# TensorE mixing of attention heads in pairs, with the waits in mix, scores and attend rearranged

A Trainium2 kernel in raw Bass, reviewed for correctness before it was run.

## The reference

~~~python
import math
import jax, jax.numpy as jnp
from jax import lax
import numpy as np
D_MODEL = 1024
BATCH = 1
SEQ = 256
DEPTH = 2
HEAD_DIM = 64
BRANCH_WIDTH = D_MODEL // 2
MIX_WIDTH = 2 * BRANCH_WIDTH
IN_WIDTH = 4 * MIX_WIDTH
N_HEADS_A = BRANCH_WIDTH // (2 * HEAD_DIM)
N_HEADS_B = BRANCH_WIDTH // HEAD_DIM
N_HEADS_C = BRANCH_WIDTH // HEAD_DIM
N_HEADS_D = BRANCH_WIDTH // HEAD_DIM
DIL_PAIRS = ((128, 1), (512, 4), (2048, 16))
MOBA_BLOCK = 256
MOBA_TOPK = 3
MOBA_CHUNK = 32
Q_BLOCK = 128
N_EVEN = (DEPTH + 1) // 2
N_ODD = DEPTH // 2
EPS = 1e-6
NEG_INF = -1e30
kernel_name = 'hybrid_diff_dilated_moba_stickbreak'
def rms_norm(x, w):
    xf = x.astype(jnp.float32)
    y = xf * lax.rsqrt(jnp.mean(xf * xf, axis=-1, keepdims=True) + EPS)
    return (y * w.astype(jnp.float32)).astype(x.dtype)
def alibi_slopes(n):
    return jnp.asarray(np.array([2.0 ** (-8.0 * (h + 1) / n) for h in range(n)], np.float32))
def split_heads(t, n):
    b, s, _ = t.shape
    return t.reshape(b, s, n, -1).transpose(0, 2, 1, 3)
def merge_heads(t):
    b, h, s, d = t.shape
    return t.transpose(0, 2, 1, 3).reshape(b, s, h * d)
def unblock(o):
    nb, b, h, blk, d = o.shape
    return o.transpose(1, 2, 0, 3, 4).reshape(b, h, nb * blk, d)
def diff_attention(q, k, v, q_norm, k_norm, lam, subln, lambda_init):
    b, s, _ = q.shape
    h = N_HEADS_A
    q = rms_norm(q.reshape(b, s, h, 2, HEAD_DIM), q_norm).transpose(0, 2, 3, 1, 4)
    k = rms_norm(k.reshape(b, s, h, 2, HEAD_DIM), k_norm).transpose(0, 2, 3, 1, 4)
    v = split_heads(v, h)
    lam = lam.astype(jnp.float32)
    lam_full = jnp.exp(jnp.sum(lam[0] * lam[1])) - jnp.exp(jnp.sum(lam[2] * lam[3])) + lambda_init
    slopes = alibi_slopes(h)
    scale = HEAD_DIM ** -0.5
    nb = s // Q_BLOCK
    kpos = jnp.arange(s)
    qb = q.reshape(b, h, 2, nb, Q_BLOCK, HEAD_DIM).transpose(3, 0, 1, 2, 4, 5)
    def block(args):
        qblk, i = args
        qpos = i * Q_BLOCK + jnp.arange(Q_BLOCK)
        dist = (qpos[:, None] - kpos[None, :]).astype(jnp.float32)
        bias = jnp.where(dist >= 0, -slopes[:, None, None] * dist, NEG_INF)
        sc = jnp.einsum('bhmqd,bhmkd->bhmqk', qblk, k).astype(jnp.float32) * scale + bias[None, :, None]
        p = jax.nn.softmax(sc, axis=-1)
        attn = p[:, :, 0] - lam_full * p[:, :, 1]
        return jnp.einsum('bhqk,bhkd->bhqd', attn.astype(v.dtype), v)
    o = unblock(lax.map(block, (qb, jnp.arange(nb))))
    o = rms_norm(o, subln) * (1.0 - lambda_init)
    return merge_heads(o)
def dilated_attention(q, k, v, q_norm, k_norm):
    b, s, _ = q.shape
    h = N_HEADS_B
    q = rms_norm(split_heads(q, h), q_norm)
    k = rms_norm(split_heads(k, h), k_norm)
    v = split_heads(v, h)
    slopes = alibi_slopes(h)
    scale = HEAD_DIM ** -0.5
    nb = s // Q_BLOCK
    qb = q.reshape(b, h, nb, Q_BLOCK, HEAD_DIM).transpose(2, 0, 1, 3, 4)
    def block(args):
        qblk, i = args
        qpos = i * Q_BLOCK + jnp.arange(Q_BLOCK)
        maxes, denoms, outs = [], [], []
        for window, dilation in DIL_PAIRS:
            offs = jnp.arange(window // dilation + 1) * dilation
            kidx = qpos[:, None] - offs[None, :]
            valid = kidx >= 0
            kidx = jnp.maximum(kidx, 0)
            kg = jnp.take(k, kidx, axis=2)
            vg = jnp.take(v, kidx, axis=2)
            sc = jnp.einsum('bhqd,bhqwd->bhqw', qblk, kg).astype(jnp.float32) * scale
            sc = sc - slopes[:, None, None] * offs.astype(jnp.float32)
            sc = jnp.where(valid, sc, NEG_INF)
            m = jnp.max(sc, axis=-1, keepdims=True)
            e = jnp.exp(sc - m)
            l = jnp.sum(e, axis=-1, keepdims=True)
            outs.append(jnp.einsum('bhqw,bhqwd->bhqd', (e / l).astype(v.dtype), vg).astype(jnp.float32))
            maxes.append(m)
            denoms.append(l)
        m_all = jnp.stack(maxes)
        wts = jnp.stack(denoms) * jnp.exp(m_all - jnp.max(m_all, axis=0))
        o = jnp.sum(wts * jnp.stack(outs), axis=0) / jnp.sum(wts, axis=0)
        return o.astype(v.dtype)
    return merge_heads(unblock(lax.map(block, (qb, jnp.arange(nb)))))
def moba_attention(q, k, v, q_norm, k_norm):
    b, s, _ = q.shape
    h = N_HEADS_C
    q = rms_norm(split_heads(q, h), q_norm)
    k = rms_norm(split_heads(k, h), k_norm)
    v = split_heads(v, h)
    nkb = -(-s // MOBA_BLOCK)
    pad = nkb * MOBA_BLOCK - s
    k_blk = jnp.pad(k, ((0, 0), (0, 0), (0, pad), (0, 0))).reshape(b, h, nkb, MOBA_BLOCK, HEAD_DIM)
    v_blk = jnp.pad(v, ((0, 0), (0, 0), (0, pad), (0, 0))).reshape(b, h, nkb, MOBA_BLOCK, HEAD_DIM)
    k_mean = jnp.mean(k_blk.astype(jnp.float32), axis=3)
    n_sel = min(MOBA_TOPK, nkb)
    n_keys = n_sel * MOBA_BLOCK
    slopes = alibi_slopes(h)
    scale = HEAD_DIM ** -0.5
    nc = s // MOBA_CHUNK
    qc = q.reshape(b, h, nc, MOBA_CHUNK, HEAD_DIM).transpose(2, 0, 1, 3, 4)
    offs = jnp.arange(MOBA_BLOCK)
    blk_ids = jnp.arange(nkb)
    bi = jnp.arange(b)[:, None, None, None]
    hi = jnp.arange(h)[None, :, None, None]
    def chunk(args):
        qblk, i = args
        qpos = i * MOBA_CHUNK + jnp.arange(MOBA_CHUNK)
        own = (i * MOBA_CHUNK) // MOBA_BLOCK
        gate = jnp.einsum('bhqd,bhnd->bhqn', qblk.astype(jnp.float32), k_mean)
        gate = jnp.where(blk_ids < own, gate, NEG_INF)
        _, sel = lax.top_k(gate, n_sel)
        sel_valid = jnp.repeat(jnp.arange(n_sel) < own, MOBA_BLOCK)
        kg = k_blk[bi, hi, sel].reshape(b, h, MOBA_CHUNK, n_keys, HEAD_DIM)
        vg = v_blk[bi, hi, sel].reshape(b, h, MOBA_CHUNK, n_keys, HEAD_DIM)
        kpos_sel = (sel[..., None] * MOBA_BLOCK + offs).reshape(b, h, MOBA_CHUNK, n_keys)
        dist_sel = (qpos[:, None] - kpos_sel).astype(jnp.float32)
        sc_sel = jnp.einsum('bhqd,bhqnd->bhqn', qblk, kg).astype(jnp.float32) * scale - slopes[:, None, None] * dist_sel
        sc_sel = jnp.where(sel_valid, sc_sel, NEG_INF)
        k_own = lax.dynamic_index_in_dim(k_blk, own, axis=2, keepdims=False)
        v_own = lax.dynamic_index_in_dim(v_blk, own, axis=2, keepdims=False)
        dist_own = (qpos[:, None] - (own * MOBA_BLOCK + offs)[None, :]).astype(jnp.float32)
        sc_own = jnp.einsum('bhqd,bhkd->bhqk', qblk, k_own).astype(jnp.float32) * scale - slopes[:, None, None] * dist_own
        sc_own = jnp.where(dist_own >= 0, sc_own, NEG_INF)
        p = jax.nn.softmax(jnp.concatenate([sc_sel, sc_own], axis=-1), axis=-1).astype(v.dtype)
        return (jnp.einsum('bhqn,bhqnd->bhqd', p[..., :n_keys], vg)
                + jnp.einsum('bhqk,bhkd->bhqd', p[..., n_keys:], v_own))
    return merge_heads(unblock(lax.map(chunk, (qc, jnp.arange(nc)))))
def stick_breaking_attention(q, k, v):
    b, s, _ = q.shape
    h = N_HEADS_D
    q = split_heads(q, h)
    k = split_heads(k, h)
    v = split_heads(v, h)
    scale = HEAD_DIM ** -0.5
    nb = s // Q_BLOCK
    kpos = jnp.arange(s)
    qb = q.reshape(b, h, nb, Q_BLOCK, HEAD_DIM).transpose(2, 0, 1, 3, 4)
    def block(args):
        qblk, i = args
        qpos = i * Q_BLOCK + jnp.arange(Q_BLOCK)
        strict = kpos[None, :] < qpos[:, None]
        z = jnp.einsum('bhqd,bhkd->bhqk', qblk, k).astype(jnp.float32) * scale
        log_keep = jnp.where(strict, jax.nn.log_sigmoid(-z), 0.0)
        log_a = jax.nn.log_sigmoid(z) + lax.cumsum(log_keep, axis=3, reverse=True) - log_keep
        a = jnp.where(strict, jnp.exp(log_a), 0.0)
        return jnp.einsum('bhqk,bhkd->bhqd', a.astype(v.dtype), v)
    return merge_heads(unblock(lax.map(block, (qb, jnp.arange(nb)))))
def setup_inputs(seed: int = 0) -> dict:
    key = jax.random.key(seed)
    ks = jax.random.split(key, 15)
    f32 = jnp.float32
    def nrm(k, shape, sd):
        return jax.random.normal(k, shape, f32) * sd
    return {
        'x': nrm(ks[0], (BATCH, SEQ, D_MODEL), 1.0),
        'c': nrm(ks[1], (BATCH, D_MODEL), 1.0),
        'norm_w': 1.0 + nrm(ks[2], (DEPTH, D_MODEL), 0.02),
        'w_mod': nrm(ks[3], (DEPTH, D_MODEL, 3 * D_MODEL), 0.5 * D_MODEL ** -0.5),
        'b_mod': nrm(ks[4], (DEPTH, 3 * D_MODEL), 0.02),
        'w_in': nrm(ks[5], (DEPTH, D_MODEL, IN_WIDTH), D_MODEL ** -0.5),
        'w_out': nrm(ks[6], (DEPTH, MIX_WIDTH, D_MODEL), MIX_WIDTH ** -0.5),
        'a_q_norm': 1.0 + nrm(ks[7], (N_EVEN, HEAD_DIM), 0.02),
        'a_k_norm': 1.0 + nrm(ks[8], (N_EVEN, HEAD_DIM), 0.02),
        'a_lambda': nrm(ks[9], (N_EVEN, 4, HEAD_DIM), 0.1),
        'a_subln': 1.0 + nrm(ks[10], (N_EVEN, 2 * HEAD_DIM), 0.02),
        'b_q_norm': 1.0 + nrm(ks[11], (N_EVEN, HEAD_DIM), 0.02),
        'b_k_norm': 1.0 + nrm(ks[12], (N_EVEN, HEAD_DIM), 0.02),
        'c_q_norm': 1.0 + nrm(ks[13], (N_ODD, HEAD_DIM), 0.02),
        'c_k_norm': 1.0 + nrm(ks[14], (N_ODD, HEAD_DIM), 0.02),
    }
def reference(x, c, norm_w, w_mod, b_mod, w_in, w_out, a_q_norm, a_k_norm, a_lambda, a_subln,
              b_q_norm, b_k_norm, c_q_norm, c_k_norm):
    c_act = jax.nn.silu(c)
    for layer in range(DEPTH):
        mod = c_act @ w_mod[layer] + b_mod[layer]
        shift, scale, gate = jnp.split(mod, 3, axis=-1)
        hdn = rms_norm(x, norm_w[layer]) * (1.0 + scale[:, None, :]) + shift[:, None, :]
        q1, k1, v1, g1, q2, k2, v2, g2 = jnp.split(hdn @ w_in[layer], 8, axis=-1)
        j = layer // 2
        if layer % 2 == 0:
            lambda_init = 0.8 - 0.6 * math.exp(-0.3 * layer)
            y1 = diff_attention(q1, k1, v1, a_q_norm[j], a_k_norm[j], a_lambda[j], a_subln[j], lambda_init)
            y2 = dilated_attention(q2, k2, v2, b_q_norm[j], b_k_norm[j])
        else:
            y1 = moba_attention(q1, k1, v1, c_q_norm[j], c_k_norm[j])
            y2 = stick_breaking_attention(q2, k2, v2)
        y = jnp.concatenate([y1 * jax.nn.silu(g1), y2 * jax.nn.silu(g2)], axis=-1) @ w_out[layer]
        x = x + gate[:, None, :] * y
    return x
_drawn_inputs = setup_inputs
def setup_inputs(seed=0):
    import zlib
    import numpy as np
    out = dict(_drawn_inputs(seed))
    spreads = {}
    factors = {'norm_w': 8.0,
     'b_mod': 3.503,
     'a_q_norm': 8.0,
     'a_k_norm': 8.0,
     'a_lambda': 8.0,
     'a_subln': 8.0,
     'b_q_norm': 8.0,
     'b_k_norm': 8.0,
     'c_q_norm': 8.0,
     'c_k_norm': 8.0}
    for name, (base, spread) in spreads.items():
        noise = np.random.default_rng([zlib.crc32(name.encode()), seed]).standard_normal(out[name].shape)
        drawn = base * np.exp(spread * noise) if base else spread * noise
        out[name] = __import__('jax').numpy.asarray(drawn.astype(out[name].dtype))
    for name, factor in factors.items():
        out[name] = (out[name] * factor).astype(out[name].dtype)
    return out
~~~

## The kernel before

This version passed the check below.

Parts that the change does not touch are left out, as marked.

~~~python
import math
from contextlib import ExitStack
import concourse.bass as bass
from concourse import mybir
F32 = mybir.dt.float32
F32R = mybir.dt.float32r
BF16 = mybir.dt.bfloat16
ALU = mybir.AluOpType
ACT = mybir.ActivationFunctionType
P = 128
D = 1024
S = 256
LAYERS = 2
KB = D // P
HD = 64
EPS = 1e-6
SCALE = HD ** -0.5
MASKED = 1e30
LAMBDA_INIT = 0.8 - 0.6 * math.exp(-0.3 * 0)
CHUNK = 512
UNIT = 256
KH = KB // 2
RAW = 6
PIECES = 3
AHEAD = 2
MAPW = 384
IN_UNITS = 16
UNITS = 20
SLOTS = 2 * UNITS
CHUNKS = UNITS // 2
ORDER = (1, 0, 2, 5, 4, 6, 3, 7)
K1, Q1, V1, K2, Q2, V2, G1, G2 = range(8)
FIRST_MAP = (11, 23)
FIRST_D = 21
TURN_LAG, PV_LAG = 2, 3
TRI_LAG, PV_LAG_D = 2, 3
MAPS = 24
TURNED = 20
GATE_AT = (26, 28, 30, 32)
SUBLN_AT = (24, 26)
MOD_AT = {(0, 2 + 3 * g // 2): divmod(g, 4) for g in range(24)}
MOD_AT.update({(1, 4 + 2 * g): divmod(24 + g, 4) for g in range(8)})
MOD_SUM_LAG = 2
MOD_SUM_AT = {(layer, h + MOD_SUM_LAG): i for (layer, h), (i, step) in MOD_AT.items() if step == 3}
MOD_PE = (3, 7)
R_C, R_NORM, R_BMOD = 0, KB, KB + LAYERS * KB
R_QK = R_BMOD + LAYERS * 3 * KB
R_SUBLN = R_QK + 6
ROWS = R_SUBLN + 1
C_ID, C_MEAN, C_HEAD, C_MEAN128, C_TRI, C_NEG = (P * i for i in range(6))
C_DIST, C_CAUSAL, C_DIL = (P * 6 + S * i for i in range(3))
C_LATE = 2 * P
CONSTS = P * 6 + S * 3
V_A, V_B, V_GATE = 0, 2 * KB, 4 * KB
V_QK = 6 * KB
V_SUBLN = V_QK + 6
V_CACT = V_SUBLN + 1
V_TMP = V_CACT + KB
V_LAM = V_TMP + 8
V_EPS = V_LAM + 8
V_N = V_EPS + 2
# ... lines 62 to 65 left out
def lo_first(layer, h):
    return h >= 2 * IN_UNITS or h % 2 == 1 and h < 24
def stored_at(h):
    return [h - (SLOTS - 4)] if SLOTS - 4 <= h < SLOTS - 1 else []
def done(n):
    return SLOTS * (n // UNITS) + next(h for h in range(SLOTS) if work(h) == (n % UNITS, 1)) + 1
def maps_at(layer, h, lag=0):
    out = []
# ... lines 74 to 80 left out
def head_of(layer, m):
    if layer == 0 and m < 8:
        return m // 2 if m % 2 else None
    return m - 4 if layer == 0 else 12 + m
def normed(layer, u):
# ... lines 86 to 96 left out
NORMS = norms()
def norm_at(layer, h):
    return [(j, kind, i) for j, (la, hh, kind, i) in enumerate(NORMS) if (la, hh) == (layer, h)]
def freed_by_vector(n):
    u = n % UNITS
    return u // 2 in (G1, G2) or u >= IN_UNITS
def frees(n, vector):
    return sum(freed_by_vector(i) == vector for i in range(n + 1))
SQUARED = [sum(kind != "rms" for _, _, kind, _ in NORMS[:j + 1]) for j in range(len(NORMS))]
UNIT_NORMS = [j for j, (_, _, kind, _) in enumerate(NORMS) if kind == "unit"]
# ... lines 107 to 112 left out
def program(nc, x, w_mod, w_in, w_out, a_lambda, vectors, consts, out):
    with ExitStack() as ctx:
        def sb(name, shape, dt=F32):
            return ctx.enter_context(nc.sbuf_tensor(name, shape, dt))
        def bank(name):
            return ctx.enter_context(nc.psum_tensor(name, [P, 512], F32))
        def sem(name):
            return ctx.enter_context(nc.semaphore(name))
# ... lines 121 to 131 left out
        qT = sb("qT", [P, 2, 4, S])
        val = sb("val", [P, 2, 2, CHUNK])
        n_raw = sb("n_raw", [P, 2, 512])
        n_sq = sb("n_sq", [P, 512])
        part_hi = sb("part_hi", [P, 2 * MAPW], F32R)
        part_lo = sb("part_lo", [P, 2 * MAPW], F32R)
        exact = sb("exact", [P, 4, P], F32R)
        n_y0 = sb("n_y0", [P, 512])
        n_t = sb("n_t", [P, 512])
        logits = sb("logits", [P, 2, 512])
        probs = sb("probs", [P, 3, 512])
        probsT = sb("probsT", [P, 2, 512])
        bias = sb("bias", [P, 2, S])
        lam = logits[:, 0, 0:4 * HD].rearrange("p (i d) -> p i d", i=4)
        acc_v = sb("acc_v", [P, CHUNK])
        acc_g = sb("acc_g", [P, 2, CHUNK])
# ... lines 148 to 158 left out
        sq_hi, sq_lo = part_hi[:, 0:512], part_lo[:, 0:512]
        sp_hi, sp_lo = ([t[:, i * MAPW:(i + 1) * MAPW] for i in range(2)] for t in (part_hi, part_lo))
        x_tok = y[:, :, :].rearrange("p a b -> p (a b)").rearrange("p (t f) -> p t f", t=2)
        out_tok = x_tok
# ... lines 163 to 165 left out
        turned = score[2]
        mixed = bank("mixed")
        final = score + [mixed]
        small = bank("small")
        def bank_of(n):
            u = n % UNITS
            return sumsq if u == IN_UNITS + 1 else proj[u % 2 if u < IN_UNITS + 2 else u - IN_UNITS - 2]
        raw_full = [sem(f"raw_full{i}") for i in range(RAW)]
# ... lines 174 to 190 left out
        half_done = sem("half_done")
        free_act, free_dve = sem("free_act"), sem("free_dve")
        xsq, xsum = sem("xsq"), sem("xsum")
        x_rms, x_normed = sem("x_rms"), sem("x_normed")
# ... lines 195 to 202 left out
        turn_ok, probsT_ok = sem("turn_ok"), sem("probsT_ok")
        pv_ok, y_raw = sem("pv_ok"), sem("y_raw")
        d_abs, d_exp, d_ln, d_sp = (sem(n) for n in ("d_abs", "d_exp", "d_ln", "d_sp"))
        sp_full_hi, sp_ok, d_tri, d_a = (sem(n) for n in ("sp_full_hi", "sp_ok", "d_tri", "d_a"))
        y_ok, y_hi_ok, y_lo_ok = sem("y_ok"), sem("y_hi_ok"), sem("y_lo_ok")
        out_T, out_ok, stored = sem("out_T"), sem("out_ok"), sem("stored")
# ... lines 209 to 236 left out
        def _(sp):
# ... lines 238 to 255 left out
            sp.dma_start(rows[:, :], vectors).then_inc(vec_in, 16)
            sp.dma_start(lam, a_lambda.rearrange("a i d -> a (i d)").broadcast_to([P, 4 * HD])
                         .rearrange("p (i d) -> p i d", i=4)).then_inc(lam_in, 16)
            sp.dma_start(cst[:, 0:C_LATE], consts[:, 0:C_LATE]).then_inc(cst_in, 16)
# ... lines 260 to 270 left out
        def _(act):
# ... lines 272 to 297 left out
            def take_unit(layer, u):
                n = UNITS * layer + u
                group, part = u // 2, u % 2
                b = proj[n % 2]
                act.wait_ge(half_done, done(n))
                if normed(layer, u):
                    r = UNIT_NORMS.index(norm_of[layer, u])
                    if r >= 2:
                        act.wait_ge(norm_ok, UNIT_NORMS[r - 2] + 1)
                    nc.scalar.activation(n_raw[:, r % 2, :], b[:, :], ACT.Copy).then_inc(free_act, 1)
                elif group in (V1, V2):
                    nc.scalar.activation(val[:, int(group == V2), :, part * UNIT:(part + 1) * UNIT],
                                         b[:, :].rearrange("p (t n) -> p t n", t=2), ACT.Copy).then_inc(free_act, 1)
                elif group == K2:
                    nc.scalar.activation(kT[:, 1, 2 * part:2 * part + 2, :],
                                         b[:, :].rearrange("p (a s) -> p a s", a=2), ACT.Copy).then_inc(free_act, 1)
                elif group == Q2:
                    nc.scalar.activation(qT[:, 1, 2 * part:2 * part + 2, :],
                                         b[:, :].rearrange("p (a s) -> p a s", a=2), ACT.Copy,
                                         scale=SCALE).then_inc(free_act, 1)
                else:
                    i = 2 * (group - G1) + part
# ... lines 320 to 331 left out
            def square_x(layer, i):
                if layer:
                    act.wait_ge(free_dve, frees(UNITS * layer - 4 + i, True))
                    act.wait_ge(y_ok, 4 * layer)
                else:
                    act.wait_ge(xT_ok, i + 1)
                nc.scalar.activation(gates[:, 2 * i:2 * i + 2, :], xT[:, 2 * i:2 * i + 2, :], ACT.Square).then_inc(xsq, 1)
            def square_hi(layer, j, kind, i):
                if j > 1:
                    act.wait_ge(ssq_ok, j)
                if kind == "unit":
                    act.wait_ge(free_act, frees(UNITS * layer + i, False))
                    src = n_raw[:, UNIT_NORMS.index(j) % 2, :]
                else:
                    act.wait_ge(y_raw, 2 * i + 2)
                    src = y[:, 2 * i:2 * i + 2, :].rearrange("p a s -> p (a s)")
                nc.scalar.activation(sq_hi, src, ACT.Square).then_inc(sq_hi_ok, 1)
# ... lines 349 to 354 left out
            for layer in range(LAYERS):
# ... lines 356 to 365 left out
                for h in range(SLOTS):
# ... lines 367 to 380 left out
                    for m in maps_at(layer, h, TURN_LAG):
                        t = head_of(layer, m)
                        if t is not None:
                            act.wait_ge(turn_ok, t + 1)
                            if t >= 2:
                                act.wait_ge(pv_ok, t - 1)
                            nc.scalar.activation(probsT[:, t % 2, 0:MAPW], turned[:, 0:MAPW], ACT.Copy).then_inc(probsT_ok, 1)
                    for m in maps_at(layer, h, PV_LAG):
                        t = head_of(layer, m)
                        if t is not None and (layer == 0 and m < 8 or m % 2):
                            blk = m // 2
                            act.wait_ge(pv_ok, t + 1)
                            nc.scalar.activation(y[:, blk, :], mixed[:, 0:S], ACT.Copy).then_inc(y_raw, 1)
                    for m in sticks_at(layer, h, TRI_LAG):
                        act.wait_ge(d_tri, m + 1)
                        act.wait_ge(pv_ok, TURNED + m - 1)
                        nc.scalar.activation(probsT[:, m % 2, 0:MAPW], score[m % 3][:, 0:MAPW], ACT.Exp).then_inc(d_a, 1)
                    for m in sticks_at(layer, h, PV_LAG_D):
                        if m % 2:
                            act.wait_ge(pv_ok, TURNED + m + 1)
                            nc.scalar.activation(y[:, 4 + m // 2, :], mixed[:, 0:S], ACT.Copy).then_inc(y_raw, 1)
                    for m in maps_at(layer, h):
                        M = 16 * layer + m
# ... lines 404 to 406 left out
                        if M >= 3:
                            act.wait_ge(turn_ok, turned_by((M - 3) // 16, (M - 3) % 16))
                        for tile, cs in enumerate((slice(0, P), slice(P, MAPW))):
                            i = nc.scalar.activation(probs[:, M % 3, cs], logits[:, M % 2, cs], ACT.Exp, scale=-1.0,
                                                     bias=stat[:, M % 2, tile:tile + 1],
                                                     accum_out=stat[:, M % 2, 2 + tile:3 + tile])
                        i.then_inc(exp_ok, 1)
                    for m in sticks_at(layer, h):
# ... lines 415 to 417 left out
                        else:
                            act.wait_ge(prob_ok, MAPS)
                        nc.scalar.activation(logits[:, m % 2, 0:MAPW], score[m % 3][:, 0:MAPW], ACT.Abs).then_inc(d_abs, 1)
                        act.wait_ge(d_abs, m + 1)
                        nc.scalar.activation(logits[:, m % 2, 0:MAPW], logits[:, m % 2, 0:MAPW], ACT.Exp, scale=-1.0).then_inc(d_exp, 1)
                        act.wait_ge(d_exp, m + 1)
                        nc.scalar.activation(logits[:, m % 2, 0:MAPW], logits[:, m % 2, 0:MAPW], ACT.Ln, bias=1.0).then_inc(d_ln, 1)
                    if layer < LAYERS - 1 and h > 2 * IN_UNITS and work(h - 1)[1]:
                        square_x(layer + 1, work(h - 1)[0] - IN_UNITS)
# ... lines 427 to 435 left out
        def _(dve):
# ... lines 437 to 448 left out
            for i in range(2):
                j = nc.vector.tensor_tensor_reduce(out=n_t[:, 0:HD], in0=lam[:, 2 * i, :], in1=lam[:, 2 * i + 1, :],
                                                   scale=1.0, scalar=0.0, op0=ALU.mult, op1=ALU.add,
                                                   accum_out=col(V_LAM + i))
# ... lines 453 to 482 left out
            def split_lo(piece):
                dve.wait_ge(hi_done, piece + 1)
                nc.vector.tensor_tensor(w_lo[:, piece % PIECES, :, :], raw_piece(piece),
                                        w_hi[:, piece % PIECES, :, :], ALU.subtract).then_inc(lo_done, 1)
            def refine(j, width, signal=None):
                dve.wait_ge(y0_sq, j + 1)
                nc.vector.scalar_tensor_tensor(out=n_t[:, 0:width], in0=sumsq[:, 0:width], scalar=EPS,
                                               in1=n_t[:, 0:width], op0=ALU.add, op1=ALU.mult).then_inc(nt_ok, 1)
                dve.wait_ge(nt_ok, j + 1)
                i = nc.vector.scalar_tensor_tensor(out=n_t[:, 0:width], in0=n_t[:, 0:width], scalar=-3.0,
                                                   in1=n_y0[:, 0:width], op0=ALU.add, op1=ALU.mult)
                if signal is None:
                    link(i)
                else:
                    i.then_inc(signal, 1)
            dve.wait_ge(vec_c, 2)
            for i in range(4):
                acc = acc_g[:, i % 2, :]
                if i >= 2:
                    dve.wait_ge(mod_T, i - 1)
                blocks = [k for k in range(KB) if k not in MOD_PE]
                for k in blocks:
                    if k % KH == 0:
# ... lines 506 to 517 left out
                    if i == 3 and k == KH - 2:
                        dve.wait_ge(mod_T, 2)
                        take_scale(0, mixed[:, 0:KB]).then_inc(scale_ok, 1)
                if i == 1:
                    refine(0, S, x_rms)
# ... lines 523 to 526 left out
            def norm_unit(j, layer, u):
                refine(j, 512)
                r = UNIT_NORMS.index(j)
                grp, part = u // 6, u % 2
                is_k = u // 2 in (K1, K2)
                w = V_QK + 4 * layer + 2 * grp + is_k
                to = kT if is_k else qT
                nc.vector.scalar_tensor_tensor(
                    out=to[:, grp, 2 * part:2 * part + 2, :],
                    in0=n_raw[:, r % 2, :].rearrange("p (a s) -> p a s", a=2), scalar=col(w),
                    in1=n_t[:, :].rearrange("p (a s) -> p a s", a=2), op0=ALU.mult, op1=ALU.mult).then_inc(norm_ok, 1)
# ... lines 538 to 542 left out
            for layer in range(LAYERS):
# ... lines 544 to 562 left out
                for h in range(SLOTS):
                    u = h // 2
                    n = UNITS * layer + u
                    for j, kind, i in norm_at(layer, h - 1) if h else []:
                        if kind == "unit":
# ... lines 568 to 572 left out
                    if h % 2 == 0 and 2 * G1 < u <= IN_UNITS:
# ... lines 574 to 576 left out
                        nc.vector.tensor_tensor(g, proj[(n - 1) % 2][:, :].rearrange("p (a s) -> p a s", a=2), g,
                                                ALU.mult).then_inc(free_dve, 1)
                        dve.wait_ge(free_dve, frees(n - 1, True))
                    if h >= 2 * IN_UNITS and work(h)[1]:
                        i = work(h)[0] - IN_UNITS
                        dve.wait_ge(half_done, SLOTS * layer + h + 1)
                        for fb in range(2):
                            k = 2 * i + fb
                            s = nc.vector.scalar_tensor_tensor(
                                out=xT[:, k, :], in0=bank_of(UNITS * layer + IN_UNITS + i)[:, fb * S:(fb + 1) * S],
                                scalar=col(V_GATE + KB * layer + k), in1=xT[:, k, :], op0=ALU.mult, op1=ALU.add)
                        s.then_inc(free_dve, 1)
                    for m in maps_at(layer, h):
                        M = 16 * layer + m
                        dve.wait_ge(score_ok, M + 1)
                        dve.wait_ge(bias_ok, M + 1)
                        if M >= 2:
                            dve.wait_ge(exp_ok, M - 1)
                        for tile, (cs, bs) in enumerate(((slice(0, P), slice(P, S)), (slice(P, MAPW), slice(0, S)))):
                            i = nc.vector.tensor_tensor_reduce(
                                out=logits[:, M % 2, cs], in0=score[M % 2][:, cs], in1=bias[:, M % 2, bs],
# ... lines 598 to 600 left out
                    if h in GATE_AT:
                        i = GATE_AT.index(h)
                        ys = y[:, 2 * i:2 * i + 2, :]
                        dve.wait_ge(y_raw, 8 * layer + 2 * i + 2)
                        nc.vector.tensor_tensor(ys, ys, gates[:, 2 * i:2 * i + 2, :], ALU.mult).then_inc(y_ok, 1)
                    if not lo_first(layer, h) and SLOTS * layer + h + AHEAD < SLOTS * LAYERS:
                        split_lo(SLOTS * layer + h + AHEAD)
                    if h % 2 and u < IN_UNITS and u // 2 in (G1, G2):
# ... lines 609 to 632 left out
                    for m in maps_at(layer, h):
                        M = 16 * layer + m
                        dve.wait_ge(exp_ok, M + 1)
                        st = stat[:, M % 2, :]
                        link(nc.vector.reciprocal(st[:, 4:6], st[:, 2:4]))
                        for tile, cs in enumerate((slice(0, P), slice(P, MAPW))):
                            if layer == 0 and m < 8 and m % 2:
                                if tile == 0:
# ... lines 641 to 649 left out
                    for m in sticks_at(layer, h):
# ... lines 651 to 653 left out
                        else:
                            dve.wait_ge(turn_ok, TURNED)
                        nc.vector.scalar_tensor_tensor(
                            out=probs[:, m % 3, 0:MAPW], in0=score[m % 3][:, 0:MAPW], scalar=0.0,
                            in1=logits[:, m % 2, 0:MAPW], op0=ALU.max, op1=ALU.add).then_inc(d_sp, 1)
                    if h in GATE_AT:
                        i = GATE_AT.index(h)
# ... lines 661 to 673 left out
        def _(pool):
            def square(layer, h):
                for j, kind, i in norm_at(layer, h):
                    if kind == "unit":
                        pool.wait_ge(free_act, frees(UNITS * layer + i, False))
                        src = n_raw[:, UNIT_NORMS.index(j) % 2, :]
                    else:
                        pool.wait_ge(y_raw, 2 * i + 2)
                        src = y[:, 2 * i:2 * i + 2, :].rearrange("p a s -> p (a s)")
                    nc.gpsimd.tensor_tensor(n_sq[:, :], src, src, ALU.mult).then_inc(sq_full, 1)
# ... lines 684 to 687 left out
            def split_softplus(m):
# ... lines 689 to 691 left out
                else:
                    pool.wait_ge(ssq_ok, len(NORMS))
                sp = probs[:, m % 3, 0:MAPW]
                nc.gpsimd.tensor_copy(sp_hi[m % 2], sp).then_inc(sp_full_hi, 1)
                pool.wait_ge(sp_full_hi, m + 1)
                nc.gpsimd.tensor_tensor(sp_lo[m % 2], sp, sp_hi[m % 2], ALU.subtract).then_inc(sp_ok, 1)
            def make_bias(layer, m):
                M = 16 * layer + m
# ... lines 700 to 734 left out
                            nc.gpsimd.tensor_scalar(w, w, scalar, 0.0, ALU.mult, ALU.add).then_inc(pool_step, 1)
                            pool.wait_ge(pool_step, 9 * i + 2 * step + 1)
                            nc.gpsimd.tensor_tensor(acc, acc, w, ALU.add).then_inc(pool_step, 1)
                        if step == 3:
                            pool.wait_ge(pool_step, 9 * i + 8)
                            pool.wait_ge(mod_part, 2 * i + 2)
                            nc.gpsimd.tensor_tensor(acc, acc, acc_v[:, :], ALU.add).then_inc(pool_step, 1)
                    for m in sticks_at(layer, h):
                        split_softplus(m)
                if layer < LAYERS - 1:
                    pool.wait_ge(mod_T, 4 + 5)
                    for k in range(1, KB - 2):
                        pool.wait_ge(xsq, 4 * (layer + 1) + k // 2 + 1)
                        so_far = gates[:, 0, :] if k == 1 else x_sum
                        nc.gpsimd.tensor_tensor(x_sum, so_far, gates[:, k, :], ALU.add).then_inc(xsum, 1)
                        pool.wait_ge(xsum, k)
                    pool.wait_ge(ssq_ok, norm_at(layer + 1, -1)[0][0] + 1)
        @block.tensor
        def _(pe):
            def mm(o, a, b, start, stop):
                return nc.tensor.matmul(o, a, b, start=start, stop=stop, skip_group_check=True)
            def mm3(o, a_hi, a_lo, b_hi, b_lo, start, stop):
                mm(o, a_hi, b_hi, start, False)
                mm(o, a_hi, b_lo, False, False)
                return mm(o, a_lo, b_hi, False, stop)
            def mod_columns(acc, sums, start=True):
                for f in range(4):
                    s = mm(sums[:, f:f + 1], acc[:, f * P:(f + 1) * P], v[:, V_EPS + 1:V_EPS + 2], start, True)
                s.then_inc(mod_T, 1)
            def x_mean_squares(layer):
                if layer:
                    pe.wait_ge(nt_ok, norm_at(layer, -1)[0][0])
                    pe.wait_ge(free_dve, frees(UNITS * layer - 3, True))
                    pe.wait_ge(xsum, KB - 3)
                    mm(sumsq[:, 0:S], mean, x_sum, True, False)
                for k in range(KB - 2 if layer else 0, KB):
                    if k % 2 == 0:
                        pe.wait_ge(xsq, 4 * layer + k // 2 + 1)
                    s = mm(sumsq[:, 0:S], mean, gates[:, k, :], k == 0, k == KB - 1)
                s.then_inc(ssq_ok, 1)
            pe.wait_ge(cst_in, 16)
            pe.wait_ge(vec_in, 16)
            nc.tensor.transpose(small[:, P:P + P], rows[:, :], ident).then_inc(cols_T, 1)
            pe.wait_ge(x_in, 16)
            for i in range(4):
                if i >= 2:
                    pe.wait_ge(xT_ok, i - 1)
                for a in range(2):
                    for t in range(2):
                        s = nc.tensor.transpose(proj[i % 2][:, a * S + t * P:a * S + (t + 1) * P],
                                                x_tok[:, t, (2 * i + a) * P:(2 * i + a + 1) * P], ident)
                s.then_inc(xT_T, 1)
            pe.wait_ge(cols_ok, 1)
            pe.wait_ge(vec_c, 2)
            sums = [bank[:, 4 * i:4 * i + 4] for bank in (mixed, small) for i in range(2)]
            for i in range(4):
                for half, k in enumerate(MOD_PE):
                    if half and i:
                        pe.wait_ge(mod_v, 2 * i)
                        mod_columns(acc_g[:, (i - 1) % 2, :], sums[i - 1], start=False)
                    wait_raw(pe, "mod_v", i, half)
                    for f in range(4):
                        j = mm(sums[i][:, f:f + 1], raw_block("mod_v", i, k)[:, f * P:(f + 1) * P],
                               v[:, V_CACT + k:V_CACT + k + 1], i % 2 == 0 and half == 0 and f == 0, False)
                    j.then_inc(mod_pe, 1)
                if i == 0:
                    x_mean_squares(0)
            pe.wait_ge(mod_v, 8)
            mod_columns(acc_g[:, 1, :], sums[3], start=False)
            def mean_squares(j, kind):
                pe.wait_ge(exact_ok, 1)
                if j:
                    pe.wait_ge(nt_ok, j)
                pe.wait_ge(sq_ok, SQUARED[j])
                ones = head_mean_r if kind == "unit" else mean128_r
                mm(sumsq[:, :], ones, sq_hi, True, False)
                mm(sumsq[:, :], ones, sq_lo, False, True).then_inc(ssq_ok, 1)
            def turn(layer, m, t):
                M = 16 * layer + m
                pe.wait_ge(prob_ok, M + 1)
                if t:
                    pe.wait_ge(probsT_ok, t)
                for b in range(3):
                    s = nc.tensor.transpose(turned[:, b * P:(b + 1) * P], probs[:, M % 3, b * P:(b + 1) * P], ident)
                s.then_inc(turn_ok, 1)
            def mix(layer, m, t):
                grp, wide = m // 8, layer == 0 and m < 8
                hh = m % 8
                if wide:
                    o, f = mixed[:, :], slice(P * (hh // 2), P * (hh // 2) + P)
                else:
                    o, f = mixed[HD * (hh % 2):HD * (hh % 2) + HD, :], slice(HD * hh, HD * hh + HD)
                if wide or m % 2 == 0:
                    pe.wait_ge(y_raw, 8 * layer + m // 2)
                mm(o[:, 0:S], val[:, grp, 0, f], probsT[:, t % 2, 0:S], True, False)
                mm(o[:, P:S], val[:, grp, 1, f], probsT[:, t % 2, S:MAPW], False, True).then_inc(pv_ok, 1)
            def scores(layer, m):
                M = 16 * layer + m
                grp, hh = m // 8, m % 8
                if m % 8 == 0:
                    pe.wait_ge(norm_ok, max(j for j in UNIT_NORMS if NORMS[j][0] == layer and NORMS[j][3] // 6 == grp) + 1)
                if m % 2:
                    return
                if M:
                    pe.wait_ge(logit_ok, M)
                pair = [(qT[HD * o:HD * o + HD, grp, hh // 2, :], kT[HD * o:HD * o + HD, grp, hh // 2, :]) for o in range(2)]
                for o, (q, k) in enumerate(pair):
                    mm(score[o][:, 0:P], q[:, 0:P], k[:, 0:P], True, True)
                for o, (q, k) in enumerate(pair):
                    mm(score[o][:, P:MAPW], q[:, P:S], k[:, 0:S], True, True).then_inc(score_ok, 1)
            def stick_logits(m):
                if m == 0:
                    pe.wait_ge(free_act, frees(UNITS + 2 * Q2 + 1, False))
                    pe.wait_ge(masks_ok, 1)
                    pe.wait_ge(logit_ok, MAPS)
                    pe.wait_ge(probsT_ok, TURNED)
                if m >= 3:
                    pe.wait_ge(d_a, m - 2)
                half = slice(HD * (m % 2), HD * (m % 2) + HD)
                q, k = qT[half, 1, m // 2, :], kT[half, 1, m // 2, :]
                mm(score[m % 3][:, 0:S], k[:, 0:P], q[:, 0:S], True, False)
                mm(score[m % 3][:, S:MAPW], k[:, P:S], q[:, P:S], False, False)
                mm(score[m % 3][:, 0:P], mask_id[:, :], mask_tri[:, :], False, False)
                mm(score[m % 3][:, S:MAPW], mask_id[:, :], mask_tri[:, :], False, False).then_inc(score_ok, 1)
            def stick_sums(m):
                pe.wait_ge(sp_ok, m + 1)
                for part in (sp_hi[m % 2], sp_lo[m % 2]):
                    mm(score[m % 3][:, 0:MAPW], tri_r, part, False, False)
                    s = mm(score[m % 3][:, P:S], neg_r, part[:, S:MAPW], False, part is sp_lo[m % 2])
                s.then_inc(d_tri, 1)
            def project(layer, h):
                u, half = work(h)
                n = UNITS * layer + u
                piece = SLOTS * layer + h
                b, wh, wl = bank_of(n), w_hi[:, piece % PIECES, :, :], w_lo[:, piece % PIECES, :, :]
                pe.wait_ge(lo_done, piece + 1)
                if half == 0 and u == IN_UNITS + 1:
                    pe.wait_ge(nt_ok, sum(la <= layer for la, _, _, _ in NORMS))
                elif half == 0 and n >= 2:
                    was = IN_UNITS - 1 + UNITS * layer if u == IN_UNITS + 3 else n - 2
                    if freed_by_vector(was):
                        pe.wait_ge(free_dve, frees(was, True))
                    else:
                        pe.wait_ge(free_act, frees(was, False))
                parts = ((0, 1), (2, 3)) if u in (0, IN_UNITS, IN_UNITS + 1) else ((0, 1, 2, 3),)
                for kks in parts:
                    for side in range(2):
                        o = b[:, side * UNIT:(side + 1) * UNIT]
                        f = slice(side * P, (side + 1) * P)
                        for kk in kks:
                            k = 4 * half + kk
                            start, stop = k == 0 and side == 0, k == KB - 1
                            if u >= IN_UNITS:
                                if u <= IN_UNITS + 1 and side == 0:
                                    pe.wait_ge(y_lo_ok, 4 * layer + k // 2 + 1)
                                s = mm3(o, wh[:, kk, f], wl[:, kk, f], y_hi[:, k, :], y_lo[:, k, :], start, stop)
                            elif u // 2 in (V1, V2):
                                s = mm3(o, h_hi[:, k, f], h_lo[:, k, f], wh[:, kk, :], wl[:, kk, :], start, stop)
                            else:
                                if u == 0 and side == 0:
                                    pe.wait_ge(h_ok, KB * layer + k + 1)
                                s = mm3(o, wh[:, kk, f], wl[:, kk, f], h_hi[:, k, :], h_lo[:, k, :], start, stop)
                s.then_inc(half_done, 1)
            def attend(layer, h):
                for j, kind, _ in norm_at(layer, h):
                    mean_squares(j, kind)
                for m in maps_at(layer, h, TURN_LAG):
                    t = head_of(layer, m)
                    if t is not None:
                        turn(layer, m, t)
                for m in maps_at(layer, h, PV_LAG):
                    t = head_of(layer, m)
                    if t is not None:
                        pe.wait_ge(probsT_ok, t + 1)
                        if m % 8 == (1 if layer == 0 and m < 8 else 0):
                            pe.wait_ge(free_act, frees(UNITS * layer + 2 * (V1 if m < 8 else V2) + 1, False))
                        mix(layer, m, t)
                for m in sticks_at(layer, h, TRI_LAG):
                    stick_sums(m)
                for m in sticks_at(layer, h, PV_LAG_D):
                    pe.wait_ge(d_a, m + 1)
                    if m == 0:
                        pe.wait_ge(free_act, frees(UNITS + 2 * V2 + 1, False))
                    mix(1, 8 + m, TURNED + m)
                for m in maps_at(layer, h):
                    scores(layer, m)
                for m in sticks_at(layer, h):
                    stick_logits(m)
                i = MOD_SUM_AT.get((layer, h))
                if i is not None:
                    pe.wait_ge(pool_step, 9 * (i + 1))
                    pe.wait_ge(mod_ok, 1 if i < 2 else 2 if i < 6 else 3)
                    o = 4 * (4 + i) if i < 2 else 32 + 4 * (i - 2)
                    mod_columns(acc_g[:, i % 2, :], small[:, o:o + 4])
            def turn_x(i):
                pe.wait_ge(free_dve, frees(UNITS * LAYERS - 4 + i, True))
                for t in range(2):
                    for f in range(2):
                        s = nc.tensor.transpose(final[i][:, (2 * t + f) * P:(2 * t + f + 1) * P],
                                                xT[:, 2 * i + f, t * P:(t + 1) * P], ident)
                s.then_inc(out_T, 1)
            for layer in range(LAYERS):
                if layer:
                    x_mean_squares(layer)
                for h in range(SLOTS):
                    if h < 2 * IN_UNITS:
                        project(layer, h)
                        attend(layer, h)
                    else:
                        project(layer, h)
                        attend(layer, h)
                        if layer == LAYERS - 1:
                            for i in stored_at(h):
                                turn_x(i)
            turn_x(3)
def constants():
    import numpy as np
    p, col = np.arange(P)[:, None], np.arange(S)[None, :]
    d = P + p - col
    count = sum(((d % dil == 0) & (d <= window)).astype(int) for window, dil in ((128, 1), (512, 4), (2048, 16)))
    inside = (d >= 0) & (count > 0)
    f = np.arange(P)[None, :]
    parts = [p == f, np.full((P, P), 1.0 / D), (p // HD == f // HD) / HD, np.full((P, P), 1.0 / P),
             -1.0 * (p >= f), np.full((P, P), -1.0),
             d, np.where(d >= 0, 0.0, MASKED), np.where(inside, -np.log(np.maximum(count, 1)), MASKED)]
    return np.concatenate([np.asarray(a, np.float32) for a in parts], axis=1)
def small_vectors(inputs):
    import numpy as np
    rows = [np.reshape(inputs[name], (-1, P)) for name in ("c", "norm_w", "b_mod")]
    rows += [np.concatenate([inputs[f"{g}_{qk}_norm"]] * 2, axis=1) for g in "abc" for qk in "qk"]
    rows += [inputs["a_subln"]]
    used = np.concatenate(rows, axis=0)
    return np.concatenate([used, np.zeros((P - len(used), P), used.dtype)], axis=0)
def kernel(**inputs):
    import numpy as np
    import concourse.bacc as bacc
    from concourse.bass_utils import run_bass_kernel_spmd
    nc = bacc.Bacc("TRN2", target_bir_lowering=False, num_devices=1)
    arrays = {f"in_{name}": np.ascontiguousarray(inputs[name]) for name in ("x", "w_mod", "w_in", "w_out", "a_lambda")}
    arrays["in_vectors"] = small_vectors({name: np.asarray(a) for name, a in inputs.items()})
    arrays["in_constants"] = constants()
    args = [nc.dram_tensor(name, a.shape, mybir.dt.from_np(a.dtype), kind="ExternalInput").ap()
            for name, a in arrays.items()]
    out = nc.dram_tensor("out_x", (1, S, D), F32, kind="ExternalOutput").ap()
    program(nc, *args, out)
    return run_bass_kernel_spmd(nc, [arrays], core_ids=[0]).results[0]["out_x"]
~~~

## The change

The two 64-wide heads that share one block of `mixed` are now multiplied by V together, at the odd map or stick of each pair. Their matmuls are issued alternately, so that the two halves of the output partitions lie next to each other in the instruction stream. The wide heads of diff attention keep their old path. The waits for `probsT`, V and the drained `mixed` bank move to the odd member, and `scores` gets a wait on `y_raw` that ties each new pair of maps to the drained output blocks.

~~~diff
--- before.py
+++ after.py
@@ -821,21 +821,27 @@
                 grp, wide = m // 8, layer == 0 and m < 8
                 hh = m % 8
                 if wide:
                     o, f = mixed[:, :], slice(P * (hh // 2), P * (hh // 2) + P)
-                else:
-                    o, f = mixed[HD * (hh % 2):HD * (hh % 2) + HD, :], slice(HD * hh, HD * hh + HD)
-                if wide or m % 2 == 0:
                     pe.wait_ge(y_raw, 8 * layer + m // 2)
-                mm(o[:, 0:S], val[:, grp, 0, f], probsT[:, t % 2, 0:S], True, False)
-                mm(o[:, P:S], val[:, grp, 1, f], probsT[:, t % 2, S:MAPW], False, True).then_inc(pv_ok, 1)
+                    mm(o[:, 0:S], val[:, grp, 0, f], probsT[:, t % 2, 0:S], True, False)
+                    mm(o[:, P:S], val[:, grp, 1, f], probsT[:, t % 2, S:MAPW], False, True).then_inc(pv_ok, 1)
+                    return
+                pair = [(mixed[HD * i:HD * i + HD, :], slice(HD * (hh - 1 + i), HD * (hh + i)), probsT[:, (t - 1 + i) % 2, :])
+                        for i in range(2)]
+                pe.wait_ge(y_raw, 8 * layer + m // 2)
+                for o, f, pT in pair:
+                    mm(o[:, 0:S], val[:, grp, 0, f], pT[:, 0:S], True, False)
+                for o, f, pT in pair:
+                    mm(o[:, P:S], val[:, grp, 1, f], pT[:, S:MAPW], False, True).then_inc(pv_ok, 1)
             def scores(layer, m):
                 M = 16 * layer + m
                 grp, hh = m // 8, m % 8
                 if m % 8 == 0:
                     pe.wait_ge(norm_ok, max(j for j in UNIT_NORMS if NORMS[j][0] == layer and NORMS[j][3] // 6 == grp) + 1)
                 if m % 2:
                     return
+                pe.wait_ge(y_raw, 8 * layer + m // 2)
                 if M:
                     pe.wait_ge(logit_ok, M)
                 pair = [(qT[HD * o:HD * o + HD, grp, hh // 2, :], kT[HD * o:HD * o + HD, grp, hh // 2, :]) for o in range(2)]
                 for o, (q, k) in enumerate(pair):
@@ -903,20 +909,21 @@
                     if t is not None:
                         turn(layer, m, t)
                 for m in maps_at(layer, h, PV_LAG):
                     t = head_of(layer, m)
-                    if t is not None:
+                    if t is not None and (layer == 0 and m < 8 or m % 2):
                         pe.wait_ge(probsT_ok, t + 1)
-                        if m % 8 == (1 if layer == 0 and m < 8 else 0):
+                        if m % 8 == 1:
                             pe.wait_ge(free_act, frees(UNITS * layer + 2 * (V1 if m < 8 else V2) + 1, False))
                         mix(layer, m, t)
                 for m in sticks_at(layer, h, TRI_LAG):
                     stick_sums(m)
                 for m in sticks_at(layer, h, PV_LAG_D):
-                    pe.wait_ge(d_a, m + 1)
-                    if m == 0:
-                        pe.wait_ge(free_act, frees(UNITS + 2 * V2 + 1, False))
-                    mix(1, 8 + m, TURNED + m)
+                    if m % 2:
+                        pe.wait_ge(d_a, m + 1)
+                        if m == 1:
+                            pe.wait_ge(free_act, frees(UNITS + 2 * V2 + 1, False))
+                        mix(1, 8 + m, TURNED + m)
                 for m in maps_at(layer, h):
                     scores(layer, m)
                 for m in sticks_at(layer, h):
                     stick_logits(m)
~~~

## The check

The check is the build for the chip, then a run in the instruction-level simulator with its race detector on. The run must end, and the outputs must be finite and agree with the reference within bounds. The ways it can end:

A. it passes
B. a data race: two accesses to the same memory (SBUF, PSUM or DRAM) that nothing orders, a PSUM bank conflict among them
C. a semaphore race: a wait that different increments can meet, or an increment or clear that is not ordered with a wait and can change what the wait sees
D. deadlock or hang: instructions wait on each other for ever, whether the build finds the cycle, the simulator stops, or the run times out
E. NaN or inf turns up in an output or on the way
F. wrong values: finite, but they differ from the reference by more than the check allows
G. a read of memory that was never written or still holds another tile's data, or an access out of bounds
H. the build refuses the kernel: no space, an operand or instruction that the hardware rules do not allow, or a check of the builder such as low-precision accumulation
I. the chip stops the program with an error

## The review, before the run

**Highest risk: the new wait in `scores`.** At every even `m` the PE now runs `pe.wait_ge(y_raw, 8 * layer + m // 2)`. ScalarE raises `y_raw` once per finished block of two maps. It does so after `act.wait_ge(pv_ok, t + 1)`, and `pv_ok` comes only from the PE's own `mix`. Scoring maps m and m+1 therefore requires that maps m-2 and m-1 have been mixed and copied out.

The PE runs in program order. `attend(layer, h)` issues `scores` for `maps_at(layer, h)` and `mix` for `maps_at(layer, h, PV_LAG)`, with `PV_LAG` 3. With one map per slot from `FIRST_MAP[0]` = 11:
- Slot 11: `scores(0, 0)` waits for `y_raw` >= 0 and passes.
- Slot 13: `scores(0, 2)` waits for `y_raw` >= 1.
- Slot 15: `mix(0, 1, 0)` would raise `pv_ok` to 1, after which ScalarE would raise `y_raw` to 1.

The PE stands at slot 13 waiting for something that its own slot 15 starts. `y_raw` is 0 and has no other source. VectorE then stops at `score_ok` >= 3, and ScalarE follows.

**Could the omitted body of `maps_at` space the maps widely enough?** Within a slot `mix` precedes `scores`, so the wait needs slot(m) >= slot(m-1) + 3 for m = 2, 4, 6. That puts map 6 at slot 20 or later, and map 7 no earlier. In layer 1, `stick_logits(0)` at slot `FIRST_D` = 21 waits for `probsT_ok` >= `TURNED` (20). Map 7 must therefore be turned by slot 21, and with `TURN_LAG` 2 it must be scored by slot 19. The two bounds contradict, so no spacing that fits the passing version satisfies the new wait. The three `probs` buffers also fit one map per slot.

The other values of this wait are harmless. Layer 0, m = 8 asks for 4 at slot 23, after the last wide mix at 21. Layer 1, m = 0 asks for 8, all of layer 0. The wait is not needed for the score banks either, since `pe.wait_ge(logit_ok, M)` already guards them.

**`probsT` reuse: safe.** ScalarE's copy of head t waits for `pv_ok` >= t-1. For even t this now comes from the paired mix in the same slot, after `turn`. That mix needs only `probsT_ok` >= t, which the previous slot supplies. The odd head's turn waits for `probsT_ok` one slot later. No cycle arises here.

**Parity: safe.** Paired heads have t = m-4, 12+m or 20+m, so odd m gives odd t. `probsT[:, (t - 1 + i) % 2, :]` picks buffers 0 and 1 in order. The V slices `HD * (hh - 1 + i)` match the old per-head slices.

**`pv_ok` counts: safe.** Each pair still gives two increments, one per head, on the last matmul of each head.

**Sticks: safe.** `d_a` >= m+1 at odd m covers both exponentials. The exponential of stick m waits for `pv_ok` >= 19+m. For even m the paired mix of m-2 and m-1 gives this in the same slot, after `stick_sums(m)`.

**V availability: safe.** The `free_act` waits moved to m % 8 == 1 and stick 1, which now issue the first mix of each group.

**PSUM `mixed`: safe.** The two heads write partitions 0–63 and 64–127. By the Trainium skill's "PSUM — Partial Sum Buffer", a starting matmul clears bits only in the quadrants it writes, so interleaving two groups by halves keeps both sums. `mix` still waits for `y_raw` before it overwrites the bank.

**Numerics, shapes, build: safe.** Operands, dtypes and the accumulation order within each head are unchanged.

The place that deserves least trust is the `y_raw` wait in `scores`, copied from `mix`, where the same threshold is right because `mix` runs three slots later.

Chances: A 3%, B 2%, C 1%, D 91%, E 0.5%, F 1%, G 0.5%, H 0.5%, I 0.5%.
Forecast: D.

## The result

The version deadlocked.

~~~text
DeadlockException: Deadlock detected!
simulate(): machine quiescent with 6 timeline(s) still parked — deadlock:
  core 0 I-117: parked on SemWait { wait: SyncWait { sync_type: semaphore, id: 128, ant_name: Some("lo_done"), wait_mode: sem_ge_imm, wait_value: Some(19), wait_reg: None }, receive_overhead_ns: 0 }
  core 0 I-1348: parked on SemWait { wait: SyncWait { sync_type: semaphore, id: 152, ant_name: Some("score_ok"), wait_mode: sem_ge_imm, wait_value: Some(3), wait_reg: None }, receive_overhead_ns: 11 }
  core 0 I-2122: parked on SemWait { wait: SyncWait { sync_type: semaphore, id: 140, ant_name: Some("sq_hi_ok"), wait_mode: sem_ge_imm, wait_value: Some(5), wait_reg: None }, receive_overhead_ns: 35 }
  core 0 I-2124: parked on DeviceAcquire { device: Engine { engine: Pool, component: WAIT_STAGE }, role: OTHER, parts: DeviceParts { mask: 65535, mode: 0 } }
  core 0 I-2911: parked on SemWait { wait: SyncWait { sync_type: semaphore, id: 159, ant_name: Some("y_raw"), wait_mode: sem_ge_imm, wait_value: Some(1), wait_reg: None }, receive_overhead_ns: 12 }
  core 0 I-376: parked on SemWait { wait: SyncWait { sync_type: semaphore, id: 153, ant_name: Some("logit_ok"), wait_mode: sem_ge_imm, wait_value: Some(3), wait_reg: None }, receive_overhead_ns: 4 }
  Core 0: DVE waits for PE, PE waits for ACT, ACT waits for DVE.
  Core 0: DVE is stuck at I-1348 (EventSemaphore, just before kernel.py:596): score_ok (Sem152) is 2 and must be >= 3. PE I-2914 (Matmult, kernel.py:755) would add 1, but comes 3 instructions after I-2911, where PE is stuck; 29 more instructions would add to it.
  Core 0: PE is stuck at I-2911 (EventSemaphore, just before kernel.py:755): y_raw (Sem159) is 0 and must be >= 1. ACT I-406 (Activation, kernel.py:393) would add 1, but comes 19 instructions after I-376, where ACT is stuck; 15 more instructions would add to it.
  Core 0: ACT is stuck at I-376 (EventSemaphore, just before kernel.py:410): logit_ok (Sem153) is 2 and must be >= 3. DVE I-5116 (ISA, kernel.py:596) would add 1, but comes 4 instructions after I-1348, where DVE is stuck; 21 more instructions would add to it.
  Core 0: SP is stuck at I-117 (DMACopy, kernel.py:255): lo_done (Sem128) is 16 and must be >= 19. DVE I-1363 (TensorTensor, kernel.py:485) would add 1, but comes 14 instructions after I-1348, where DVE is stuck; 63 more instructions would add to it.
[cut]
~~~

## The repair

A later version passed the same check. Against the failing version:

~~~diff
--- before.py
+++ after.py
@@ -834,19 +834,18 @@
                 for o, f, pT in pair:
                     mm(o[:, P:S], val[:, grp, 1, f], pT[:, S:MAPW], False, True).then_inc(pv_ok, 1)
             def scores(layer, m):
                 M = 16 * layer + m
                 grp, hh = m // 8, m % 8
                 if m % 8 == 0:
                     pe.wait_ge(norm_ok, max(j for j in UNIT_NORMS if NORMS[j][0] == layer and NORMS[j][3] // 6 == grp) + 1)
                 if m % 2:
                     return
-                pe.wait_ge(y_raw, 8 * layer + m // 2)
                 if M:
                     pe.wait_ge(logit_ok, M)
                 pair = [(qT[HD * o:HD * o + HD, grp, hh // 2, :], kT[HD * o:HD * o + HD, grp, hh // 2, :]) for o in range(2)]
                 for o, (q, k) in enumerate(pair):
                     mm(score[o][:, 0:P], q[:, 0:P], k[:, 0:P], True, True)
                 for o, (q, k) in enumerate(pair):
                     mm(score[o][:, P:MAPW], q[:, P:S], k[:, 0:S], True, True).then_inc(score_ok, 1)
             def stick_logits(m):
                 if m == 0:
~~~

## Why

The fault is one added line in `scores`: `pe.wait_ge(y_raw, 8 * layer + m // 2)`. It sits after `if m % 2: return`, so it runs for every even `m`.

**The chain that raises `y_raw`.** Only ScalarE increments it, with a copy of `mixed`. That copy waits on `act.wait_ge(pv_ok, t + 1)`, and `pv_ok` is raised only by the PE's own `mix`. So scoring map 2 asks that maps 0 and 1 have already been mixed and drained.

**Code order on each engine.**
- On the PE, `scores(0, 2)` comes before `mix(0, 1, 0)`, the first `mix`. Scores are issued with lag 0 and mixing with `PV_LAG` 3. With one map per slot from slot 11, these are slots 13 and 15.
- On ScalarE, the Exp of map 2 comes before the first `y_raw` copy. The tool puts that copy 19 instructions after the wait in front of that Exp.
- On VectorE, the logits of map 2 need the scores of map 2.

**Who waits for whom.** The PE waits for `y_raw` >= 1, which is 0. VectorE waits for `score_ok` >= 3, which is 2. ScalarE waits for `logit_ok` >= 3, which is 2. The tool closes the cycle as "DVE waits for PE, PE waits for ACT, ACT waits for DVE."

The cycle does not depend on where ScalarE stands. Had ScalarE reached its copy, it would still need `pv_ok` >= 1, which comes from a PE matmul behind the wait. The PE is in effect waiting for itself.

**The counts fit.** `scores(0, 0)` gives two increments of `score_ok`, so 2 places the PE at map 2. The tool names 30 further instructions that add to `score_ok` (one plus 29). With the 2 done that is 32, which is 24 maps plus 8 sticks. For `y_raw` it names 16 in all and for `logit_ok` 22, or 24 with the 2 done. No increment is missing; only the order is wrong.

`lo_done` at 16 fits slot 13. There `lo_first(0, 13)` is true and piece 15 would be split before the maps, if the omitted lines split pieces 0 and 1 before the loop.

SP is held up behind VectorE through `lo_done`. The two remaining parked entries, on `sq_hi_ok` and on the Pool wait stage, do not appear in the printed cycle.

**The repair** removes that single line. This is a cure, because the wait protected nothing that other waits do not cover:
- The `score` banks are guarded by `pe.wait_ge(logit_ok, M)`, kept in `scores`.
- The `mixed` bank is guarded by `pe.wait_ge(y_raw, 8 * layer + m // 2)` in `mix`, also kept. There the same threshold is right, since it asks only for earlier blocks, whose `mix` calls precede it on the PE.
- `probsT` is guarded by the `pv_ok` wait on ScalarE.

The pairing in `mix`, the `m % 2` conditions in `attend` and the moved `free_act` and `d_a` waits are untouched by the repair. The repaired version passed with them, so they do not deadlock by themselves.

**Not settled.** The body of `maps_at` is left out, so the slot numbers rest on one map per slot from the slots in `FIRST_MAP`. By the same schedule, even maps 4, 6, 10, 12 and 14 of layer 0, and 2, 4 and 6 of layer 1, would have blocked later. The run stopped at the first case, so this is not run.

## On a chip

A chip would be expected to hang too (not run): the PE's queue would stop at a semaphore value that only its own later matmuls lead to. This rests on the code's order and on the Trainium skill's "Debugging Trainium Hangs", which names an unsatisfiable set of semaphore waits as a cause of hangs.

## The review in hindsight

The deciding step was to follow the new wait back to its source: "`y_raw` is 0 and has no other source", with `mix` two slots behind on the same engine. The values and the map the review predicted are those the tool reported: `y_raw` 0, VectorE at `score_ok` >= 3, then ScalarE. It also did not lean on the assumed spacing alone. It argued that slots wide enough for the wait, counted from slot 11, contradict `FIRST_D` and `TURN_LAG`.

One real flaw is the sentence "The other values of this wait are harmless." After naming m = 2, 4 and 6, it checked only layer 0, m = 8 and layer 1, m = 0, the first maps of their groups. Maps 10, 12 and 14 of layer 0 need `blk` 4, 5 and 6 drained (counts of 5, 6 and 7), whose `mix` also lies after them on the PE under the review's own schedule. For m = 10, map 9 would be scored with map 8 at slot 23 and mixed at 27, while the wait stands at 25. This did not change the forecast.

## What to carry to other kernels

When a wait is added to an early stage of a software-pipelined kernel, trace its semaphore back through every engine to the instruction that starts the chain, and compare that instruction's place in the same engine's stream with the wait. If every increment that could meet the threshold hangs on an instruction later on the waiting engine, no timing can satisfy it. A threshold that is right in a late stage (`mix`) need not be right in a stage that runs several slots ahead of it (`scores`), even with the same formula. Check which wait already guards the buffer before adding another; here `logit_ok` did for the score banks.
